# A change to a kernel

A Trainium2 kernel in raw Bass. Each change is traced through the code before it is run; then its result is given, and at the end why.

## The inputs

From the reference program:

~~~python
D_MODEL = 1024
BATCH = 1
SEQ = 128
DEPTH = 2
DEC_BATCH = 1
DEC_SEQ = 256
PAST_LEN = 128
GRID_W = 64
CHUNK = 128
Q_BLOCK = 128
SGU_GROUPS = 4
SGU_WIDTH = 256
MLA_HEADS = 4
MLA_Q_LORA = 256
MLA_KV_LORA = 128
MLA_NOPE = 64
MLA_ROPE = 32
MLA_V = 64
NA_HEADS = 4
NA_HEAD_DIM = 64
NA_WIN_ROWS = 8
NA_WIN_COLS = 16
DIFF_HEADS = 4
DIFF_QK_DIM = 64
DIFF_V_DIM = 2 * DIFF_QK_DIM
N_BRANCHES = 4
PEER_HEADS = 8
PEER_N_KEYS = 128
PEER_N_EXPERTS = PEER_N_KEYS * PEER_N_KEYS
PEER_KEY_DIM = 256
PEER_TOPK = 16
PEER_TOKEN_BLOCK = 128
ROPE_THETA = 10000.0
LN_EPS = 1e-6
NEG_BIG = -1e30
DEEPNORM_ALPHA = (2 * DEPTH) ** 0.25
DEEPNORM_BETA = (8 * DEPTH) ** -0.25
SPLITS = (SGU_WIDTH, SGU_WIDTH,
          MLA_Q_LORA, MLA_KV_LORA, MLA_ROPE,
          NA_HEADS * NA_HEAD_DIM, NA_HEADS * NA_HEAD_DIM, NA_HEADS * NA_HEAD_DIM,
          DIFF_HEADS * 2 * DIFF_QK_DIM, DIFF_HEADS * 2 * DIFF_QK_DIM, DIFF_HEADS * DIFF_V_DIM)
IN_WIDTH = sum(SPLITS)
~~~

The reference program's inputs, by name, type and shape:

~~~text
x_prompt: float32 [1, 128, 1024]
x_sample: float32 [1, 256, 1024]
cache_mla_ckv: float32 [1, 2, 128, 128]
cache_mla_krope: float32 [1, 2, 128, 32]
cache_na_k: float32 [1, 2, 128, 4, 64]
cache_na_v: float32 [1, 2, 128, 4, 64]
cache_diff_k: float32 [1, 2, 128, 4, 128]
cache_diff_v: float32 [1, 2, 128, 4, 128]
c: float32 [1, 1024]
c_ctx: float32 [1024]
w_mod: float32 [2, 1024, 6144]
b_mod: float32 [2, 6144]
w_in: float32 [2, 1024, 3232]
sgu_norm_g: float32 [2, 256]
sgu_w: float32 [2, 4, 128, 128]
sgu_b: float32 [2, 4, 128]
mla_q_norm_g: float32 [2, 256]
mla_w_uq: float32 [2, 256, 384]
mla_kv_norm_g: float32 [2, 128]
mla_w_ukv: float32 [2, 128, 512]
na_rpb: float32 [2, 4, 15, 31]
diff_lambda_q1: float32 [2, 64]
diff_lambda_k1: float32 [2, 64]
diff_lambda_q2: float32 [2, 64]
diff_lambda_k2: float32 [2, 64]
diff_norm_g: float32 [2, 128]
w_branch_a: float32 [2, 256, 1024]
w_branch_b: float32 [2, 256, 1024]
w_branch_c: float32 [2, 256, 1024]
w_branch_d: float32 [2, 512, 1024]
w_gate: float32 [2, 1024, 4096]
b_gate: float32 [2, 4096]
w_out: float32 [2, 1024, 1024]
ln1_g: float32 [2, 1024]
ln1_b: float32 [2, 1024]
peer_w_q: float32 [2, 1024, 2048]
peer_subkeys: float32 [2, 8, 2, 128, 128]
peer_u: float32 [2, 16384, 1024]
peer_v: float32 [2, 16384, 1024]
ln2_g: float32 [2, 1024]
ln2_b: float32 [2, 1024]
~~~

## The kernel

This version passes the check below. Parts that the changes do not touch are left out, as marked.

~~~python
from contextlib import ExitStack
import math
import numpy as np
import concourse.bass as bass
from concourse import mybir
F32 = mybir.dt.float32
I32 = mybir.dt.int32
U32 = mybir.dt.uint32
ALU = mybir.AluOpType
ACT = mybir.ActivationFunctionType
AX = mybir.AxisListType
P = 128
D = 1024
KD = D // P
DEPTH = 2
NT = 3
GRID_W = 64
EPS = 1e-6
ALPHA = (2 * DEPTH) ** 0.25
HEADS = 4
NOPE, ROPE, MV = 64, 32, 64
MQK = NOPE + ROPE
NA_D = 64
DQK, DV = 64, 128
PH, TOPK, NKEYS = 8, 16, 128
NEXP = NKEYS * NKEYS
KSEL = PH * TOPK
NEG_BIG = -1e30
LOWEST = -3.0e38
IN_W = 3232
AU, AV, CQ, CKV, KR, NQ, NK, NV, DQ, DK, DVO = 0, 256, 512, 768, 896, 928, 1184, 1440, 1696, 2208, 2720
C_CKV, C_KR, C_NK, C_NV, C_DK, C_DV, C_W = 0, 128, 160, 416, 672, 1184, 1696
OUT_A, OUT_B, OUT_C, OUT_D = 0, 256, 512, 768
# ... lines 34 to 36 left out
W_SLOT = 4 * 512
W_RING = 3
TT_FIRST = [0, 3, 7, 11]
B_NQ, B_NK, B_DQ, B_DK, TT_BLOCKS = 3, 5, 7, 11, 15
TT_SRC = [[CQ, CQ + 128, CKV], [NQ, NQ + 128, NK, NK + 128],
          [DQ + 128 * i for i in range(4)], [DK + 128 * i for i in range(4)]]
TT_CACHE = {0: [(2, C_CKV)], 1: [(2, C_NK), (3, C_NK + 128)], 3: [(i, C_DK + 128 * i) for i in range(4)]}
BRANCH_K = [2, 2, 2, 4]
HEAD_LAG = 2
P_BUFS = 6
S_UQ, S_UKV, S_SW, S_W = 0, 768, 1280, 1792
STAGES = [(0, (1, 2)), (0, (0,)), (1, (1, 2)), (1, (0,))]
LATENT, CONTEXT = (0, 2), (1, 3)
EXPERT_TILES = [(0, 1), (0, 2), (0, 0), (1, 1), (1, 2), (1, 0)]
TILE_NO = {lt: n for n, lt in enumerate(EXPERT_TILES)}
PAIR = 2
STEPS = KSEL // PAIR
ALL_STEPS = STEPS * len(EXPERT_TILES)
ALL_EXPERTS = PAIR * ALL_STEPS
LAG_GELU, LAG_WTS, LAG_DIAG, LAG_SUM = 1, 2, 3, 4
V_LAG = 6
SMALL = 8
TIGHT = 2
U_SMALL, V_SMALL, U_MORE, V_MORE = 4, 7, 5, 3
RINGS = U_SMALL + V_SMALL
MORE_AT = 15232
SHARE = [4, 4, 2, 4, 4, 4]
def by_vector(e):
    k, every = e % KSEL, SHARE[e // KSEL]
    return k >= 8 and k % every == every - 1
SUM_NO, _sums = [], {True: 0, False: 0}
for _e in range(ALL_EXPERTS):
    SUM_NO.append(_sums[by_vector(_e)])
    _sums[by_vector(_e)] += 1
def sums_before(e, vector):
    return sum(by_vector(i) == vector for i in range(e))
def row_slots(small, more, first_small, first_more):
    slot, use, before, last = [], [], [], {}
    for e in range(ALL_EXPERTS):
        n, k = e // KSEL, e % KSEL
        names = [first_small + i for i in range(small)] + ([first_more + i for i in range(more)] if n != TIGHT else [])
        s = names[k % len(names)]
        slot.append(s)
        use.append(1 + sum(1 for x in slot[:-1] if x == s))
        before.append(last.get(s))
        last[s] = e
    return slot, use, before
U_SLOT, U_USE, U_BEFORE = row_slots(U_SMALL, U_MORE, 0, RINGS)
V_SLOT, V_USE, V_BEFORE = row_slots(V_SMALL, V_MORE, U_SMALL, RINGS + U_MORE)
M_BANKS = 6
HEAD_GROUPS = 2
HG = PH // HEAD_GROUPS
TOPK_PIECES = 15
BEST_PIECE = 11
def spread(ap, axis, n):
    shape = list(ap.shape)
    shape[axis] = n
    return ap.broadcast_to(shape)
def heads_of(m):
    return [(i, kind, h) for kind in "BCD" for i in range(len(STAGES[m][1])) for h in range(HEADS)]
def head_step(m, w):
    heads = heads_of(m)
    scores = [("s", m, w, n) for n in range(2 if heads[w][1] == "D" else 1)] if w < len(heads) else []
    pt = [("pt", m, w - HEAD_LAG)] if 0 <= w - HEAD_LAG < len(heads) else []
    o = [("o", m, w - HEAD_LAG - 1)] if w > HEAD_LAG else []
    return scores, pt + o
# ... lines 103 to 115 left out
def gates_first(m):
    return [("gate", m, 0, n) for n in range(4)]
def middle_order(m):
    heads = heads_of(m)
    per = len(heads) // 3
    for w in range(len(heads) + HEAD_LAG + 1):
# ... lines 122 to 124 left out
        if i == 0:
# ... lines 126 to 129 left out
            for n, x in enumerate(late):
                share[wait + n * (steps - wait) // len(late)].append(x)
        yield from scores
        yield from share[i]
        yield from rest
def mod_stage(l, j):
    return 0 if l == 0 and j < 10 else 1
def modt(l, j):
    return ("modt", mod_stage(l, j), j, l)
def mod_items(l, parts):
    out, parts = [], list(parts)
    for n, j in enumerate(parts):
        if 4 <= j < 10:
            out += [("macc", mod_stage(l, j), j, k, l) for k in range(2)] + [modt(l, j)]
        else:
            out += [("mod", mod_stage(l, j), j, l)] + ([modt(l, parts[n - 1])] if n else [])
    return out if 4 <= parts[-1] < 10 else out + [modt(l, parts[-1])]
def stage_items(m):
    l, tiles = STAGES[m]
    T = len(tiles)
    blocks = T + (m in LATENT)
    out = [("begin", m)]
    if m == 0:
        out += mod_items(0, range(4))
    out += [("hT", m, i, q) for i in range(T) for q in range(2)]
    for j in range(7):
        out += [("proj", m, j, i) for i in range(T)]
        if m == 0 and j < 6:
            out += mod_items(0, [4 + j])
        if m == 1:
            out += [mod_items(0, (10, 11)), mod_items(1, range(4)), mod_items(1, [4]), mod_items(1, [5]), mod_items(1, [6]),
                    mod_items(1, [7]), mod_items(1, [8])][j]
    out += [("norms", m)] + gates_first(m)
    out += [("sgu", m, i) for i in range(T)]
    out += [("tt", m, i, g) for i in range(blocks) for g in range(4) if i < T or g in TT_CACHE]
    out += [("mq", m, i) for i in range(T)]
    out += [("kv", m, b) for b in range(blocks)]
    out += [("mqt", m, i) for i in range(T)]
    out += [("mkt", m, b) for b in range(blocks)]
    out += list(middle_order(m)) + [("outs", m)] + branch_items(m, 3)
    out += [("mix", m, j, i) for j in range(2) for i in range(T)]
    for i in range(T):
        out += [("ln1", m, i)] + [("h2T", m, i, q) for q in range(2)]
    out += [("h2", m, i, q) for i in range(T) for q in range(2)]
    for c in range(16):
        out.append(("pq", m, c))
        if m == 1 and c in (3, 7):
            out += mod_items(1, [9] if c == 3 else (10, 11))
    out += [("ps", m, i, q) for i in range(T) for q in range(4)]
    out += [("topk", m, i, g, n) for i in range(T) for g in range(HEAD_GROUPS) for n in range(TOPK_PIECES)]
    return out
WORK = [x for m in range(len(STAGES)) for x in stage_items(m)]
PLACE = {x: n for n, x in enumerate(WORK)}
def cost(x):
    T = len(STAGES[x[1]][1])
    return {"mod": 7, "modt": 1, "macc": 6, "hT": 1, "proj": 7, "norms": 12 * T, "gate": 1.8 * T, "sgu": 1, "tt": 1,
            "mq": 2, "kv": 1, "mqt": 1, "mkt": 1, "s": 1.5, "pt": 1, "o": 1, "ot": 1, "br": 0.6 * T, "outs": 8, "gb": 1.5,
            "mix": 7, "ln1": 9, "h2T": 2, "h2": 1, "pq": 1.8 * T, "ps": 1, "topk": 2.5}.get(x[0], 0)
def deal(first, last, steps):
    total = sum(cost(x) for x in WORK[first:last])
    out, done, n = [], 0.0, first
    for i in range(len(steps)):
        while n < last and done < total * (i + 1) / len(steps):
            done += cost(WORK[n])
            n += 1
        out.append(n)
    return out
def schedule():
    at = [0] * (ALL_STEPS + LAG_SUM)
    begin = [PLACE[("begin", m)] for m in range(4)] + [len(WORK)]
    spare = 12
    for late, early, lo, hi in ((0, 2, 0, 2 * STEPS), (2, 4, 3 * STEPS, 5 * STEPS)):
        body = range(lo, hi - spare)
        for n, place in zip(body, deal(PLACE[("topk", late, 0, 1, 2)], begin[early], body)):
            at[n] = place
        for n in range(hi - spare, hi + LAG_SUM):
            at[n] = begin[early]
    body = range(2 * STEPS + LAG_SUM, 3 * STEPS)
    for n, place in zip(body, deal(begin[2], PLACE[("topk", 2, 0, 0, 0)], body)):
        at[n] = place
    for n in range(5 * STEPS + LAG_SUM, ALL_STEPS + LAG_SUM):
        at[n] = len(WORK)
    assert at == sorted(at)
    return at
def finish_items(n):
    return [("fsum", n)] + [("fg", n, q) for q in range(2)] + [("fin", n)] + [("fl", n, q) for q in range(4)]
def program():
    at, g, out = schedule(), 0, []
    for place in range(len(WORK) + 1):
        while g < len(at) and at[g] <= place:
            out.append(("step", g))
            if g >= STEPS and g % STEPS == LAG_SUM - 1:
                out += finish_items(g // STEPS - 1)
            g += 1
        out += WORK[place:place + 1]
    return out
PROGRAM = program()
EXPERT_WORK = ("step", "fsum", "fg", "fin", "fl")
FIXED_BY = {"proj": "a", "gate": "a", "sgu": "v", "mq": "v", "kv": "a", "mqt": "v", "mkt": "a", "pt": "a", "ot": "a",
            "gb": "a", "o": "v", "br": "v", "mix": "v", "fg": "a", "fl": "v"}
def evacuator(x):
    kind = x[0]
    if kind in ("hT", "h2T", "h2", "ps"):
        return "av"[x[3] % 2]
    if kind == "pq":
        return "av"[x[2] % 2]
    if kind in ("mod", "modt"):
        return "v" if x[2] < 10 else "a"
    if kind == "tt":
        return "v" if x[3] == 0 else "a"
    if kind == "s":
# ... lines 241 to 243 left out
NO_PSUM = ("begin", "macc", "norms", "outs", "ln1_rows", "ln1", "topk", "step", "fsum", "fin")
ITEMS = [x for x in PROGRAM if x[0] not in NO_PSUM]
INDEX = {x: n for n, x in enumerate(ITEMS)}
EVAC_BY = [evacuator(x) for x in ITEMS]
EVAC_COUNT = []
# ... lines 249 to 252 left out
ROWS = [x[1:] for x in WORK if x[0] == "s"]
ROW_NO = {x: n for n, x in enumerate(ROWS)}
LOCAL = {x: n - ROW_NO[(x[0], 0, 0)] for n, x in enumerate(ROWS)}
D_HEADS = [x for x in ROWS if heads_of(x[0])[x[1]][1] == "D" and x[2] == 0]
C_HEADS = [x for x in ROWS if heads_of(x[0])[x[1]][1] == "C" and x[0] in LATENT]
SLOTS = []
# ... lines 259 to 278 left out
SLOT_OF = {s: n for n, s in enumerate(SLOTS)}
def last_item(s):
    m, T = s[1], len(STAGES[s[1]][1])
    if s[0] == "mod":
        return ("modt" if 4 <= s[3] < 10 else "mod", m, s[3], s[2])
    if s[0] == "in":
        return ("proj", m, s[2], T - 1)
    if s[0] == "small":
        return ("kv", m, T - 1 + (m in LATENT))
    if s[0] == "gate":
        return ("gate", m, s[2], 4 * s[3] + 3)
    if s[0] == "branch":
        return ("br", m, s[2], 4 * s[3] + 3)
    if s[0] == "out":
        return ("mix", m, s[2], T - 1)
    if s[0] == "pq":
        return ("pq", m, 4 * s[2] + 3)
    return ("ps", m, T - 1, 3)
PACK = ([("mod", j, k) for j in range(12) for k in range(2)] + [("in", j, k) for j in range(7) for k in range(2)] + [("small",)]
# ... lines 298 to 300 left out
PACK_OF = {s: n for n, s in enumerate(PACK)}
def slot_width(s):
    if s[0] == "small":
        return S_W
    if s[0] == "branch":
        return BRANCH_K[s[2]] * 512
    if s[0] == "in":
        return 4 * min(512, IN_W - 512 * s[2])
    return W_SLOT
class Views:
    def __init__(self, work, words, T):
# ... lines 312 to 314 left out
        at = [0]
        def take(n):
            at[0] += n
            return at[0] - n
        def region(o, n):
            assert o + n <= words
            return work[:, o:o + n]
        self.T, self.N, self.blocks = T, N, blocks
        self.hT = region(take(KD * N), KD * N).rearrange("p (k n) -> p k n", k=KD)
# ... lines 324 to 339 left out
        so = take(4 * N)
        self.sg = region(so, 4 * N).rearrange("p (n q) -> p n q", n=4)
        if latent:
            outT = [to, to + 2 * N, to + B_NQ * keys, to + B_DQ * keys]
            assert 4 * N <= 3 * keys
            self.modacc = region(so, 1024).rearrange("p (c n) -> p c n", c=2)
            self.nbs = region(take(768), 768).rearrange("p (r n) -> p r n", r=2)
            self.turn = self.nbs.rearrange("p r n -> p (r n)")
            extra = take(2 * 384)
# ... lines 349 to 369 left out
        self.S = [region(end + 2048 * i, 2048).rearrange("p (c n) -> p c n", c=16) for i in range(T)]
# ... lines 371 to 379 left out
M_WORDS = 25952
def build(nc, a, outs):
    with ExitStack() as ctx:
        def sb(name, words, dt=F32):
            return ctx.enter_context(nc.sbuf_tensor(name, [P, words], dt))
        def sem(name):
            return ctx.enter_context(nc.semaphore(name))
# ... lines 387 to 405 left out
        wts = sb("wts", SMALL)
        ring = sb("ring", RINGS * D)
        psum = ctx.enter_context(nc.psum_tensor("psum", [P, 8, 512], F32))
# ... lines 409 to 411 left out
        VIEW = [by_size[len(tiles)] for _, tiles in STAGES]
        def row(s):
            return ring[:, s * D:(s + 1) * D] if s < RINGS else work[:, MORE_AT + (s - RINGS) * D:MORE_AT + (s - RINGS + 1) * D]
        def h2_of(t):
            return h2a[:, :] if t == 0 else by_size[2].h2[:, t - 1, :]
# ... lines 417 to 423 left out
        macc_ready, xn_ready, norms_ready, new_ready, kb_ready = (
            sem(n) for n in ("macc_ready", "xn_ready", "norms_ready", "new_ready", "kb_ready"))
# ... lines 426 to 428 left out
        outs_ready, merge_done, x_ready = sem("outs_ready"), sem("merge_done"), sem("x_ready")
        best_ready, gate_exp, experts_ready = sem("best_ready"), sem("gate_exp"), sem("experts_ready")
        got = [sem(f"got{i}") for i in range(RINGS + U_MORE + V_MORE)]
        dots_ready, gelu_ready, wts_ready, diags_made, rows_added, rows_acc = (
            sem(n) for n in ("dots_ready", "gelu_ready", "wts_ready", "diags_made", "rows_added", "rows_acc"))
        sums_ready, sums_free = sem("sums_ready"), sem("sums_free")
        def bank(name):
            return psum[:, INDEX[name] % M_BANKS, :]
        def full(eng, name):
            eng.wait_ge(psum_full, INDEX[name] + 1)
        def evacuated(eng, name):
            n = INDEX[name]
            eng.wait_ge({"v": dve_evac, "a": act_evac, "p": probs_ready}[EVAC_BY[n]], probs_count(name) if EVAC_BY[n] == "p" else EVAC_COUNT[n])
        def probs_count(name):
            return ROW_NO[name[1:]] + 1
        def all_evacuated(eng, names_):
            for who in "va":
                last = [n for n in names_ if EVAC_BY[INDEX[n]] == who]
                if last:
                    evacuated(eng, max(last, key=lambda n: INDEX[n]))
        def key_blocks(m):
            return list(range(VIEW[m].blocks))
        with nc.Block() as block:
# ... lines 452 to 478 left out
            def _(pe):
                pe.wait_ge(setup_loaded, 16 * 7)
                pe.wait_ge(silu_done, 1)
                def slot(s, k):
                    n = SLOT_OF[s]
                    pe.wait_ge(w_ready[n % W_RING], 16 * (n // W_RING + 1))
                    base, width = n % W_RING * W_SLOT, slot_width(s)
                    return wring[:, base:base + width].rearrange("p (k n) -> p k n", k=k)
                def room(name):
                    if INDEX[name] >= M_BANKS:
                        evacuated(pe, ITEMS[INDEX[name] - M_BANKS])
                    return bank(name)
# ... lines 491 to 505 left out
                def expert_work(it):
# ... lines 507 to 509 left out
                    elif kind == "fsum":
                        pe.wait_ge(rows_acc, sums_before(KSEL * (n + 1), True))
                        for q in range(2):
                            last = nc.tensor.matmul(psum[:, 6 + q, :], ident, acc[:, 512 * q:512 * (q + 1)], start=False, stop=True)
# ... lines 514 to 525 left out
                for it in PROGRAM:
# ... lines 527 to 532 left out
                    T, N = v.T, v.N
# ... lines 534 to 541 left out
                    elif kind == "modt":
                        j = it[2]
                        out = room(it)
                        if j < 4 or j >= 10:
                            evacuated(pe, ("mod", m, j, it[3]))
                        else:
                            pe.wait_ge(macc_ready, 6 * it[3] + j - 3)
                        for n in range(4):
                            if j < 4 or j >= 10:
                                last = nc.tensor.transpose(out[:, 2 * n:2 * n + 2], v.modacc[0:2, j % 2, n * P:(n + 1) * P], ident[0:2, 0:2])
                            else:
                                for c in range(2):
# ... lines 554 to 556 left out
                    elif kind in ("hT", "h2T"):
                        i, q = it[2:]
                        out = room(it)
                        pe.wait_ge(xn_ready, 2 * sum(len(t_) for _, t_ in STAGES[:m]) + (T if kind == "h2T" else 0) + i + 1)
                        for k in range(4):
                            last = nc.tensor.transpose(out[:, k * P:(k + 1) * P], v.xn[:, i, (4 * q + k) * P:(4 * q + k + 1) * P], ident)
# ... lines 563 to 612 left out
                    elif kind == "gb":
                        q = it[2]
                        out = room(it)
                        if m in LATENT:
                            evacuated(pe, modt(l, 9))
                        c = min(tiles[0], 1)
                        for k in range(4):
                            last = nc.tensor.matmul(out[:, k * P:(k + 1) * P], spread(modT[l][:, 16 + 4 * q + k, c:c + 1], 1, P), ident,
# ... lines 621 to 650 left out
                    elif kind == "kv":
# ... lines 652 to 654 left out
                        nc.tensor.matmul(out, v.TT[:, 2, b * P:(b + 1) * P], small[:, S_UKV:S_UKV + 512],
                                         start=True, stop=True).then_inc(psum_full, 1)
                    elif kind == "mqt":
                        i = it[2]
# ... lines 659 to 762 left out
            def _(act):
                act.wait_ge(setup_loaded, 16 * 7)
                nc.scalar.activation(silu, silu, ACT.Silu).then_inc(silu_done, 1)
                def taken(ins):
                    return ins.then_inc(act_evac, 1)
                sq, psq = [0], [0]
                def square_roots(width, scale):
                    sq[0] += 1
                    act.wait_ge(sq_in, sq[0])
                    nc.scalar.activation(stat[:, 16:16 + width], stat[:, 0:width], ACT.Sqrt,
                                         bias=consts[:, K_EPS:K_EPS + 1], scale=scale).then_inc(sq_out, 1)
                def expert_step(g):
                    p = g - LAG_GELU
                    if 0 <= p < ALL_STEPS:
                        act.wait_ge(dots_ready, PAIR * (p + 1))
                        s = PAIR * p % SMALL
                        nc.scalar.activation(acts[:, s:s + PAIR], dots[:, s:s + PAIR], ACT.Gelu).then_inc(gelu_ready, 1)
                    p = g - LAG_DIAG
                    if 0 <= p < ALL_STEPS:
                        act.wait_ge(wts_ready, p + 1)
                        for e in range(PAIR * p, PAIR * (p + 1)):
# ... lines 784 to 786 left out
                            if d >= SMALL:
                                act.wait_ge(rows_added, d - SMALL + 1)
                            nc.scalar.activation(wdiag[:, d % SMALL, :], ident, ACT.Identity, scale=wts[:, e % SMALL:e % SMALL + 1])\
                                .then_inc(diags_made, 1)
# ... lines 791 to 804 left out
                def shift_scale(it, sh, sc):
                    kind, m, i, q = it
                    l, tiles = STAGES[m]
                    c = min(tiles[0], 1)
                    full(act, it)
                    if m in LATENT:
                        evacuated(act, modt(l, 3 if kind == "hT" else 9))
                    for k in range(4):
                        n = 4 * q + k
                        last = nc.scalar.activation(VIEW[m].hT[:, n, i * P:(i + 1) * P], bank(it)[:, k * P:(k + 1) * P], ACT.Identity,
                                                    bias=modT[l][:, sh + n, c:c + 1], scale=modT[l][:, sc + n, c:c + 1])
                    taken(last)
                for it in PROGRAM:
# ... lines 818 to 822 left out
                    l, tiles = STAGES[m]
                    T, N = v.T, v.N
                    if kind == "begin":
                        if m in LATENT:
                            if m:
                                act.wait_ge(x_ready, 2)
                                full(act, ("ps", m - 1, 0, 3))
                            act.dma_start(rows[:, :], a["rows"][l:l + 1, 0:R_L1G].broadcast_to([P, R_L1G])).then_inc(rows_in, 16)
                            act.dma_start(v.cache, a["cache"][l]).then_inc(cache_in, 16)
                            act.dma_start(v.bias.rearrange("p t h n -> p (t h n)"), a["rpb"][l]).then_inc(bias_in, 16)
                        square_roots(T, 1.0)
                    elif kind in ("hT", "h2T"):
# ... lines 835 to 838 left out
                        if it[3]:
                            full(act, modt(it[3], 9))
                        taken(nc.scalar.copy(v.modacc[0:2, it[2] % 2, :], bank(it)[0:2, :]))
                    elif kind == "modt" and it[2] >= 10:
                        full(act, it)
                        j = it[2]
                        l_ = it[3]
# ... lines 846 to 853 left out
                        taken(nc.scalar.activation(v.proj[:, i, 512 * j:512 * j + width], bank(it)[:, 0:width], ACT.Gelu if j == 0 else ACT.Copy))
                    elif kind == "norms":
                        square_roots(3 * T, 1.0)
                        if m in LATENT:
                            act.wait_ge(lam_in, l + 1)
                            nc.scalar.activation(stat[:, 48:50], stat[:, 46:48], ACT.Exp).then_inc(lam_out, 1)
                        else:
                            act.wait_ge(new_ready, l + 1)
                            for n, (c, width) in enumerate([(CKV, 128), (KR, 32), (NK, 256), (NV, 256), (DK, 512), (DVO, 512)]):
                                act.dma_start(outs[2 + n][l], v.proj[:, 0, c:c + width]).then_inc(stored, 16)
                    elif kind == "gate":
# ... lines 865 to 870 left out
                            evacuated(act, ("br", m, 0, i - 4))
                        elif i == 0:
                            act.wait_ge(cols_ready, DEPTH)
                            if m in LATENT:
                                evacuated(act, modt(l, 9))
                        taken(nc.scalar.activation(v.sg[:, n % 4, :], bank(it)[:, 0:N], ACT.Tanh, scale=0.5,
                                                   bias=cols[:, l, C_BG + i:C_BG + i + 1]))
                    elif kind == "tt" and it[3]:
# ... lines 879 to 947 left out
            def _(dve):
                dve.wait_ge(setup_loaded, 16 * 7)
                steps = [0]
                def step(ins):
                    steps[0] += 1
                    ins.then_inc(dve_step, 1)
                def sync():
                    dve.wait_ge(dve_step, steps[0])
                def link(ins):
                    step(ins)
                    sync()
                def taken(ins):
                    return ins.then_inc(dve_evac, 1)
                sq, psq = [0], [0]
                def roots(width):
                    sync()
                    sq[0] += 1
                    dve.sem_inc(sq_in, 1)
                    dve.wait_ge(sq_out, sq[0])
                    link(nc.vector.reciprocal(stat[:, 32:32 + width], stat[:, 16:16 + width]))
                bn = stat[:, 160:256]
                def mean_var(slot_, src, width):
                    nb = (width + 511) // 512
                    part = bn[:, 12 * (slot_ % 3):12 * (slot_ % 3) + 6 * nb]
                    for i in range(nb):
                        step(nc.vector.bn_stats(part[:, 6 * i:6 * i + 6], src[:, i * (width // nb):(i + 1) * (width // nb)]))
                    sync()
                    link(nc.vector.bn_aggr(bn[:, 36 + 2 * slot_:38 + 2 * slot_], part))
                    step(nc.vector.tensor_copy(stat[:, slot_:slot_ + 1], bn[:, 37 + 2 * slot_:38 + 2 * slot_]))
                def expert_step(g):
                    if g < ALL_STEPS:
# ... lines 979 to 983 left out
                        for e in range(PAIR * g, PAIR * (g + 1)):
                            u = row(U_SLOT[e])
                            dve.wait_ge(got[U_SLOT[e]], 16 * U_USE[e])
                            nc.vector.tensor_tensor_reduce(u, u, h2_of(t), 1.0, 0.0, ALU.mult, ALU.add,
                                                           dots[:, e % SMALL:e % SMALL + 1]).then_inc(dots_ready, 1)
                    p = g - LAG_WTS
                    if 0 <= p < ALL_STEPS:
                        e = PAIR * p
                        s, tk = e % SMALL, EXPERT_TILES[e // KSEL][1] * KSEL + e % KSEL
                        dve.wait_ge(gelu_ready, p + 1)
                        if e >= SMALL:
                            dve.wait_ge(diags_made, sums_before(e - SMALL + PAIR, False))
                        nc.vector.tensor_tensor(wts[:, s:s + PAIR], acts[:, s:s + PAIR], gates[:, tk:tk + PAIR], ALU.mult).then_inc(wts_ready, 1)
                        for e in range(PAIR * p, PAIR * (p + 1)):
                            if by_vector(e):
                                add_row(e)
                def add_row(e):
                    n, w, v_row = e // KSEL, wts[:, e % SMALL:e % SMALL + 1], row(V_SLOT[e])
                    dve.wait_ge(wts_ready, e // PAIR + 1)
                    dve.wait_ge(got[V_SLOT[e]], 16 * V_USE[e])
                    if SUM_NO[e] == sums_before(KSEL * n, True):
                        if n:
                            dve.wait_ge(sums_ready, n)
                        ins = nc.vector.tensor_scalar(acc[:, :], v_row, w, None, ALU.mult)
                    else:
                        dve.wait_ge(rows_acc, SUM_NO[e])
                        ins = nc.vector.scalar_tensor_tensor(out=acc[:, :], in0=v_row, scalar=w, in1=acc[:, :], op0=ALU.mult, op1=ALU.add)
                    ins.then_inc(rows_acc, 1)
                def expert_work(it):
                    kind, n = it[0:2]
# ... lines 1014 to 1051 left out
                def normalised(m, i, k):
                    nc.vector.tensor_scalar(VIEW[m].xn[:, i, :], x[:, STAGES[m][1][i], :], bn[:, 36 + 2 * k:37 + 2 * k], stat[:, 32 + k:33 + k],
                                            ALU.subtract, ALU.mult).then_inc(xn_ready, 1)
                def shift_scale(it, sh, sc):
                    kind, m, i, q = it
                    l, tiles = STAGES[m]
                    c = min(tiles[0], 1)
                    full(dve, it)
                    if m in LATENT:
                        evacuated(dve, modt(l, 3 if kind == "hT" else 9))
                    for k in range(4):
                        n = 4 + k
                        last = nc.vector.tensor_scalar(VIEW[m].hT[:, n, i * P:(i + 1) * P], bank(it)[:, k * P:(k + 1) * P],
                                                       modT[l][:, sc + n, c:c + 1], modT[l][:, sh + n, c:c + 1], ALU.mult, ALU.add)
                    taken(last)
# ... lines 1067 to 1086 left out
                def rotate(dst, src, t, groups, half, kc, ks, hold):
                    cs = spread(consts[:, kc + (t - 1) * half:kc + t * half].unsqueeze(1), 1, groups)
                    sn = spread(consts[:, ks + (t - 1) * half:ks + t * half].unsqueeze(1), 1, groups)
                    x1, x2 = src[:, :, 0:half], src[:, :, half:2 * half]
                    bufs = [hold[:, i * groups * half:(i + 1) * groups * half].rearrange("p (g n) -> p g n", g=groups) for i in range(4)]
                    for b_, (u, w) in zip(bufs, [(x1, cs), (x2, sn), (x2, cs), (x1, sn)]):
                        step(nc.vector.tensor_tensor(b_, u, w, ALU.mult))
                    sync()
                    step(nc.vector.tensor_tensor(dst[:, :, 0:half], bufs[0], bufs[1], ALU.subtract))
                    return nc.vector.tensor_tensor(dst[:, :, half:2 * half], bufs[2], bufs[3], ALU.add)
                def norms(m):
                    v, (l, tiles) = VIEW[m], STAGES[m]
                    T = v.T
# ... lines 1100 to 1107 left out
                                                                scalar=bn[:, 36 + 2 * n:37 + 2 * n],
                                                                in1=bn[:, 37 + 2 * n:38 + 2 * n], op0=ALU.mult, op1=ALU.add))
                    roots(3 * T)
                    if m in LATENT:
                        dve.wait_ge(rows_in, 16 * (l + 1))
                    for i in range(T):
                        av = v.proj[:, i, AV:AV + 256]
# ... lines 1115 to 1131 left out
                            kr = v.proj[:, i, KR:KR + 32].rearrange("p (g n) -> p g n", g=1)
                            link(rotate(kr, kr, t, 1, 16, K_C16, K_S16, v.hold))
                    dve.sem_inc(norms_ready, 1)
                    if m in LATENT:
                        for i in range(2):
                            q1 = rows[:, R_LAM + 128 * i:R_LAM + 128 * i + 64]
                            k1 = rows[:, R_LAM + 128 * i + 64:R_LAM + 128 * i + 128]
# ... lines 1139 to 1147 left out
                def ln1(m, i):
                    v, (l, tiles) = VIEW[m], STAGES[m]
                    xt = x[:, tiles[i], :]
                    if i == 0:
                        dve.wait_ge(ln1_in, 16 * (m + 1))
                    mean_var(0, xt, D)
                    roots(1)
                    link(nc.vector.scalar_tensor_tensor(out=xt, in0=xt, scalar=bn[:, 36:37], in1=v.ln1[:, 0:D], op0=ALU.subtract, op1=ALU.mult))
                    link(nc.vector.scalar_tensor_tensor(out=xt, in0=xt, scalar=stat[:, 32:33], in1=v.ln1[:, D:2 * D], op0=ALU.mult, op1=ALU.add))
                    mean_var(0, xt, D)
                    roots(1)
                    normalised(m, i, 0)
# ... lines 1160 to 1179 left out
                def top_experts(m, i, g):
# ... lines 1181 to 1221 left out
                    link(nc.vector.tensor_scalar(selA, selA, cols[:, l, C_LO:C_LO + 1], None, ALU.add))
                    nc.vector.tensor_copy(experts[:, t * KSEL + n0:t * KSEL + n0 + HG * TOPK], selA).then_inc(experts_ready, 1)
                    dve.wait_ge(gate_exp, HEAD_GROUPS * TILE_NO[(l, t)] + g + 1)
                    link(nc.vector.tensor_reduce(stat[:, 0:HG], gt, AX.X, ALU.add))
                    link(nc.vector.reciprocal(stat[:, 32:32 + HG], stat[:, 0:HG]))
# ... lines 1227 to 1236 left out
                for it in PROGRAM:
# ... lines 1238 to 1243 left out
                    T, N = v.T, v.N
                    if kind == "begin":
                        if l:
                            dve.wait_ge(x_ready, max(TILE_NO[(l - 1, t)] for t in tiles) + 1)
                        for i in range(T):
                            mean_var(i, x[:, tiles[i], :], D)
# ... lines 1250 to 1252 left out
                    elif kind == "mod" and it[2] < 10:
                        full(dve, it)
                        if it[2] > 1:
                            full(dve, modt(it[3], it[2] - 2))
                        elif it[3]:
                            full(dve, modt(0, 10 + it[2]))
                        taken(nc.vector.tensor_copy(v.modacc[0:2, it[2] % 2, :], bank(it)[0:2, :]))
                    elif kind == "modt" and it[2] < 10:
                        j, l_ = it[2:]
                        full(dve, it)
                        taken(nc.vector.tensor_tensor(modT[l_][:, 4 * j:4 * j + 4, :], bank(it)[:, 0:8].rearrange("p (n c) -> p n c", c=2),
# ... lines 1264 to 1417 left out
            def _(pool):
                pool.wait_ge(setup_loaded, 16 * 7)
                def ask(table, e, slot):
                    at = EXPERT_TILES[e // KSEL][1] * KSEL + e % KSEL
                    index = bass.IndirectOffsetOnAxis(ap=experts[:, at:at + 1], axis=0)
                    pool.indirect_dma_start(row(slot), None, a[table], index).then_inc(got[slot], 16)
                def ask_v(e):
                    b = V_BEFORE[e]
                    if b is not None:
                        pool.wait_ge(rows_acc if by_vector(b) else rows_added, SUM_NO[b] + 1)
                    ask("peer_v", e, V_SLOT[e])
                v_next = 0
                for e in range(ALL_EXPERTS):
                    if e % (HG * TOPK) == 0:
                        if e == KSEL * (TIGHT + 1):
                            for v_next in range(v_next, e):
                                ask_v(v_next)
                            v_next = e
# ... lines 1436 to 1444 left out
_OUTS = [(1, 128, 1024), (1, 256, 1024), (2, 128, 128), (2, 128, 32), (2, 128, 256), (2, 128, 256), (2, 128, 512), (2, 128, 512)]
_SHAPES = [(1, 128, 1024), (1, 256, 1024), (1, 2, 128, 128), (1, 2, 128, 32), (1, 2, 128, 4, 64), (1, 2, 128, 4, 64),
           (1, 2, 128, 4, 128), (1, 2, 128, 4, 128)]
def shape_constants():
# ... lines 1449 to 1454 left out
    c[:, K_MA:K_MA + 256] = np.tile(np.where(inside, 0.0, NEG_BIG), (2, 4))
# ... lines 1456 to 1469 left out
    def put(key, block):
        pack[:, PACK_OF[key], :, 0:block.shape[-1]] = block
    def rows_of(w, col, width, k0, nk):
        block = w[:, k0 * P:(k0 + nk) * P, col:col + width].reshape(DEPTH, nk, P, width)
        return block.transpose(0, 2, 1, 3).reshape(DEPTH, P, nk * width)
# ... lines 1475 to 1512 left out
def kernel(**inputs):
    import concourse.bacc as _bacc
    from concourse.bass_utils import run_bass_kernel_spmd as _run
    nc = _bacc.Bacc("TRN2", target_bir_lowering=False, num_devices=1)
    arrays = {f"in_{n}": w for n, w in layouts({k: np.asarray(w) for k, w in inputs.items()}).items()}
    a = {n[3:]: nc.dram_tensor(n, w.shape, F32, kind="ExternalInput").ap() for n, w in arrays.items()}
    outs = [nc.dram_tensor(f"out_{i}", s, F32, kind="ExternalOutput").ap() for i, s in enumerate(_OUTS)]
    build(nc, a, outs)
    r = _run(nc, [arrays], core_ids=[0])
    return tuple(r.results[0][f"out_{i}"].reshape(s) for i, s in enumerate(_SHAPES))
~~~

## The check

Each version is built for the chip and then run in the instruction-level simulator with its race detector on. The run must end, and the outputs must be finite and agree with the reference within bounds. A version can fail by a data race, a semaphore race, a deadlock, NaN or inf, wrong values, a read of memory that it has not written, or a refusal by the build. The simulator fills memory that was never written with NaN and refuses most reads of bytes that still belong to an earlier tile.

## Change 1, to the kernel above

~~~diff
--- before.py
+++ after.py
@@ -45,9 +45,9 @@
 HEAD_LAG = 2
 P_BUFS = 6
 S_UQ, S_UKV, S_SW, S_W = 0, 768, 1280, 1792
-STAGES = [(0, (1, 2)), (0, (0,)), (1, (1, 2)), (1, (0,))]
-LATENT, CONTEXT = (0, 2), (1, 3)
-EXPERT_TILES = [(0, 1), (0, 2), (0, 0), (1, 1), (1, 2), (1, 0)]
+STAGES = [(0, (0,)), (0, (1, 2)), (1, (0,)), (1, (1, 2))]
+LATENT, CONTEXT = (1, 3), (0, 2)
+EXPERT_TILES = [(0, 0), (0, 1), (0, 2), (1, 0), (1, 1), (1, 2)]
 TILE_NO = {lt: n for n, lt in enumerate(EXPERT_TILES)}
 PAIR = 2
 STEPS = KSEL // PAIR
@@ -56,14 +56,14 @@
 LAG_GELU, LAG_WTS, LAG_DIAG, LAG_SUM = 1, 2, 3, 4
 V_LAG = 6
 SMALL = 8
-TIGHT = 2
+TIGHT = (0, 3)
 U_SMALL, V_SMALL, U_MORE, V_MORE = 4, 7, 5, 3
 RINGS = U_SMALL + V_SMALL
 MORE_AT = 15232
-SHARE = [4, 4, 2, 4, 4, 4]
+SHARE = [2, 4, 4, 2, 4, 4]
 def by_vector(e):
     k, every = e % KSEL, SHARE[e // KSEL]
-    return k >= 8 and k % every == every - 1
+    return k >= 2 * LAG_SUM and k % every == every - 1
 SUM_NO, _sums = [], {True: 0, False: 0}
 for _e in range(ALL_EXPERTS):
     SUM_NO.append(_sums[by_vector(_e)])
@@ -74,7 +74,7 @@
     slot, use, before, last = [], [], [], {}
     for e in range(ALL_EXPERTS):
         n, k = e // KSEL, e % KSEL
-        names = [first_small + i for i in range(small)] + ([first_more + i for i in range(more)] if n != TIGHT else [])
+        names = [first_small + i for i in range(small)] + ([first_more + i for i in range(more)] if n not in TIGHT else [])
         s = names[k % len(names)]
         slot.append(s)
         use.append(1 + sum(1 for x in slot[:-1] if x == s))
@@ -132,33 +132,32 @@
         yield from scores
         yield from share[i]
         yield from rest
-def mod_stage(l, j):
-    return 0 if l == 0 and j < 10 else 1
+def mod_stage(l):
+    return CONTEXT[l]
 def modt(l, j):
-    return ("modt", mod_stage(l, j), j, l)
+    return ("modt", mod_stage(l), j, l)
+def mod_by_vector(l, j):
+    return 4 <= j < (12 if l == 0 else 10)
 def mod_items(l, parts):
     out, parts = [], list(parts)
     for n, j in enumerate(parts):
-        if 4 <= j < 10:
-            out += [("macc", mod_stage(l, j), j, k, l) for k in range(2)] + [modt(l, j)]
+        if mod_by_vector(l, j):
+            out += [("macc", mod_stage(l), j, k, l) for k in range(2)] + [modt(l, j)]
         else:
-            out += [("mod", mod_stage(l, j), j, l)] + ([modt(l, parts[n - 1])] if n else [])
-    return out if 4 <= parts[-1] < 10 else out + [modt(l, parts[-1])]
+            out += [("mod", mod_stage(l), j, l)] + ([modt(l, parts[n - 1])] if n else [])
+    return out if mod_by_vector(l, parts[-1]) else out + [modt(l, parts[-1])]
 def stage_items(m):
     l, tiles = STAGES[m]
     T = len(tiles)
     blocks = T + (m in LATENT)
     out = [("begin", m)]
-    if m == 0:
-        out += mod_items(0, range(4))
+    if m in CONTEXT:
+        out += mod_items(l, range(4))
     out += [("hT", m, i, q) for i in range(T) for q in range(2)]
     for j in range(7):
         out += [("proj", m, j, i) for i in range(T)]
-        if m == 0 and j < 6:
-            out += mod_items(0, [4 + j])
-        if m == 1:
-            out += [mod_items(0, (10, 11)), mod_items(1, range(4)), mod_items(1, [4]), mod_items(1, [5]), mod_items(1, [6]),
-                    mod_items(1, [7]), mod_items(1, [8])][j]
+        if m in CONTEXT and j < 6:
+            out += mod_items(l, [4 + j])
     out += [("norms", m)] + gates_first(m)
     out += [("sgu", m, i) for i in range(T)]
     out += [("tt", m, i, g) for i in range(blocks) for g in range(4) if i < T or g in TT_CACHE]
@@ -173,8 +172,8 @@
     out += [("h2", m, i, q) for i in range(T) for q in range(2)]
     for c in range(16):
         out.append(("pq", m, c))
-        if m == 1 and c in (3, 7):
-            out += mod_items(1, [9] if c == 3 else (10, 11))
+        if m in CONTEXT and c == 3:
+            out += mod_items(l, [10]) + mod_items(l, [11])
     out += [("ps", m, i, q) for i in range(T) for q in range(4)]
     out += [("topk", m, i, g, n) for i in range(T) for g in range(HEAD_GROUPS) for n in range(TOPK_PIECES)]
     return out
@@ -198,17 +197,21 @@
     at = [0] * (ALL_STEPS + LAG_SUM)
     begin = [PLACE[("begin", m)] for m in range(4)] + [len(WORK)]
     spare = 12
-    for late, early, lo, hi in ((0, 2, 0, 2 * STEPS), (2, 4, 3 * STEPS, 5 * STEPS)):
-        body = range(lo, hi - spare)
-        for n, place in zip(body, deal(PLACE[("topk", late, 0, 1, 2)], begin[early], body)):
+    for m in CONTEXT:
+        lo = STEPS * TILE_NO[(STAGES[m][0], 0)]
+        start = LAG_SUM if m else 0
+        body = range(lo + start, lo + STEPS)
+        first = begin[m + 1] if m else PLACE[("topk", m, 0, 1, 2)]
+        for n in range(lo, lo + start):
+            at[n] = begin[m + 1]
+        for n, place in zip(body, deal(first, PLACE[("topk", m + 1, 0, 0, 0)], body)):
             at[n] = place
-        for n in range(hi - spare, hi + LAG_SUM):
-            at[n] = begin[early]
-    body = range(2 * STEPS + LAG_SUM, 3 * STEPS)
-    for n, place in zip(body, deal(begin[2], PLACE[("topk", 2, 0, 0, 0)], body)):
-        at[n] = place
-    for n in range(5 * STEPS + LAG_SUM, ALL_STEPS + LAG_SUM):
-        at[n] = len(WORK)
+        first, last = PLACE[("topk", m + 1, 0, 1, 2)], begin[min(m + 3, 4)]
+        body = range(lo + STEPS, lo + 3 * STEPS - spare if m == 0 else lo + STEPS + 20)
+        for n, place in zip(body, deal(first, last, body)):
+            at[n] = place
+        for n in range(body.stop, lo + 3 * STEPS + LAG_SUM):
+            at[n] = last
     assert at == sorted(at)
     return at
 def finish_items(n):
@@ -234,7 +237,7 @@
     if kind == "pq":
         return "av"[x[2] % 2]
     if kind in ("mod", "modt"):
-        return "v" if x[2] < 10 else "a"
+        return "v" if x[2] < 10 or mod_by_vector(x[3], x[2]) else "a"
     if kind == "tt":
         return "v" if x[3] == 0 else "a"
     if kind == "s":
@@ -280,7 +283,7 @@
 def last_item(s):
     m, T = s[1], len(STAGES[s[1]][1])
     if s[0] == "mod":
-        return ("modt" if 4 <= s[3] < 10 else "mod", m, s[3], s[2])
+        return ("modt" if mod_by_vector(s[2], s[3]) else "mod", m, s[3], s[2])
     if s[0] == "in":
         return ("proj", m, s[2], T - 1)
     if s[0] == "small":
@@ -342,7 +345,6 @@
         if latent:
             outT = [to, to + 2 * N, to + B_NQ * keys, to + B_DQ * keys]
             assert 4 * N <= 3 * keys
-            self.modacc = region(so, 1024).rearrange("p (c n) -> p c n", c=2)
             self.nbs = region(take(768), 768).rearrange("p (r n) -> p r n", r=2)
             self.turn = self.nbs.rearrange("p r n -> p (r n)")
             extra = take(2 * 384)
@@ -542,12 +544,13 @@
                     elif kind == "modt":
                         j = it[2]
                         out = room(it)
-                        if j < 4 or j >= 10:
+                        by_vector_ = mod_by_vector(it[3], j)
+                        if not by_vector_:
                             evacuated(pe, ("mod", m, j, it[3]))
                         else:
-                            pe.wait_ge(macc_ready, 6 * it[3] + j - 3)
+                            pe.wait_ge(macc_ready, 8 * it[3] + j - 3)
                         for n in range(4):
-                            if j < 4 or j >= 10:
+                            if not by_vector_:
                                 last = nc.tensor.transpose(out[:, 2 * n:2 * n + 2], v.modacc[0:2, j % 2, n * P:(n + 1) * P], ident[0:2, 0:2])
                             else:
                                 for c in range(2):
@@ -613,8 +616,7 @@
                     elif kind == "gb":
                         q = it[2]
                         out = room(it)
-                        if m in LATENT:
-                            evacuated(pe, modt(l, 9))
+                        evacuated(pe, modt(l, 9))
                         c = min(tiles[0], 1)
                         for k in range(4):
                             last = nc.tensor.matmul(out[:, k * P:(k + 1) * P], spread(modT[l][:, 16 + 4 * q + k, c:c + 1], 1, P), ident,
@@ -807,8 +809,7 @@
                     l, tiles = STAGES[m]
                     c = min(tiles[0], 1)
                     full(act, it)
-                    if m in LATENT:
-                        evacuated(act, modt(l, 3 if kind == "hT" else 9))
+                    evacuated(act, modt(l, 3 if kind == "hT" else 9))
                     for k in range(4):
                         n = 4 * q + k
                         last = nc.scalar.activation(VIEW[m].hT[:, n, i * P:(i + 1) * P], bank(it)[:, k * P:(k + 1) * P], ACT.Identity,
@@ -823,11 +824,13 @@
                     l, tiles = STAGES[m]
                     T, N = v.T, v.N
                     if kind == "begin":
-                        if m in LATENT:
-                            if m:
-                                act.wait_ge(x_ready, 2)
-                                full(act, ("ps", m - 1, 0, 3))
+                        if m:
+                            full(act, ("ps", m - 1, len(STAGES[m - 1][1]) - 1, 3))
+                        if m in CONTEXT:
                             act.dma_start(rows[:, :], a["rows"][l:l + 1, 0:R_L1G].broadcast_to([P, R_L1G])).then_inc(rows_in, 16)
+                        else:
+                            if l:
+                                act.wait_ge(x_ready, 3)
                             act.dma_start(v.cache, a["cache"][l]).then_inc(cache_in, 16)
                             act.dma_start(v.bias.rearrange("p t h n -> p (t h n)"), a["rpb"][l]).then_inc(bias_in, 16)
                         square_roots(T, 1.0)
@@ -839,7 +842,7 @@
                         if it[3]:
                             full(act, modt(it[3], 9))
                         taken(nc.scalar.copy(v.modacc[0:2, it[2] % 2, :], bank(it)[0:2, :]))
-                    elif kind == "modt" and it[2] >= 10:
+                    elif kind == "modt" and EVAC_BY[INDEX[it]] == "a":
                         full(act, it)
                         j = it[2]
                         l_ = it[3]
@@ -854,10 +857,9 @@
                         taken(nc.scalar.activation(v.proj[:, i, 512 * j:512 * j + width], bank(it)[:, 0:width], ACT.Gelu if j == 0 else ACT.Copy))
                     elif kind == "norms":
                         square_roots(3 * T, 1.0)
-                        if m in LATENT:
+                        if m in CONTEXT:
                             act.wait_ge(lam_in, l + 1)
                             nc.scalar.activation(stat[:, 48:50], stat[:, 46:48], ACT.Exp).then_inc(lam_out, 1)
-                        else:
                             act.wait_ge(new_ready, l + 1)
                             for n, (c, width) in enumerate([(CKV, 128), (KR, 32), (NK, 256), (NV, 256), (DK, 512), (DVO, 512)]):
                                 act.dma_start(outs[2 + n][l], v.proj[:, 0, c:c + width]).then_inc(stored, 16)
@@ -871,8 +873,7 @@
                             evacuated(act, ("br", m, 0, i - 4))
                         elif i == 0:
                             act.wait_ge(cols_ready, DEPTH)
-                            if m in LATENT:
-                                evacuated(act, modt(l, 9))
+                            evacuated(act, modt(l, 9))
                         taken(nc.scalar.activation(v.sg[:, n % 4, :], bank(it)[:, 0:N], ACT.Tanh, scale=0.5,
                                                    bias=cols[:, l, C_BG + i:C_BG + i + 1]))
                     elif kind == "tt" and it[3]:
@@ -993,7 +994,11 @@
                         dve.wait_ge(gelu_ready, p + 1)
                         if e >= SMALL:
                             dve.wait_ge(diags_made, sums_before(e - SMALL + PAIR, False))
+                        if e >= SMALL and sums_before(e - SMALL + PAIR, True):
+                            dve.wait_ge(rows_acc, sums_before(e - SMALL + PAIR, True))
                         nc.vector.tensor_tensor(wts[:, s:s + PAIR], acts[:, s:s + PAIR], gates[:, tk:tk + PAIR], ALU.mult).then_inc(wts_ready, 1)
+                    p = g - LAG_SUM
+                    if 0 <= p < ALL_STEPS:
                         for e in range(PAIR * p, PAIR * (p + 1)):
                             if by_vector(e):
                                 add_row(e)
@@ -1057,8 +1062,7 @@
                     l, tiles = STAGES[m]
                     c = min(tiles[0], 1)
                     full(dve, it)
-                    if m in LATENT:
-                        evacuated(dve, modt(l, 3 if kind == "hT" else 9))
+                    evacuated(dve, modt(l, 3 if kind == "hT" else 9))
                     for k in range(4):
                         n = 4 + k
                         last = nc.vector.tensor_scalar(VIEW[m].hT[:, n, i * P:(i + 1) * P], bank(it)[:, k * P:(k + 1) * P],
@@ -1108,7 +1112,7 @@
                                                                 scalar=bn[:, 36 + 2 * n:37 + 2 * n],
                                                                 in1=bn[:, 37 + 2 * n:38 + 2 * n], op0=ALU.mult, op1=ALU.add))
                     roots(3 * T)
-                    if m in LATENT:
+                    if m in CONTEXT:
                         dve.wait_ge(rows_in, 16 * (l + 1))
                     for i in range(T):
                         av = v.proj[:, i, AV:AV + 256]
@@ -1132,7 +1136,7 @@
                             kr = v.proj[:, i, KR:KR + 32].rearrange("p (g n) -> p g n", g=1)
                             link(rotate(kr, kr, t, 1, 16, K_C16, K_S16, v.hold))
                     dve.sem_inc(norms_ready, 1)
-                    if m in LATENT:
+                    if m in CONTEXT:
                         for i in range(2):
                             q1 = rows[:, R_LAM + 128 * i:R_LAM + 128 * i + 64]
                             k1 = rows[:, R_LAM + 128 * i + 64:R_LAM + 128 * i + 128]
@@ -1255,9 +1259,9 @@
                         if it[2] > 1:
                             full(dve, modt(it[3], it[2] - 2))
                         elif it[3]:
-                            full(dve, modt(0, 10 + it[2]))
+                            full(dve, modt(0, 11))
                         taken(nc.vector.tensor_copy(v.modacc[0:2, it[2] % 2, :], bank(it)[0:2, :]))
-                    elif kind == "modt" and it[2] < 10:
+                    elif kind == "modt" and EVAC_BY[INDEX[it]] == "v":
                         j, l_ = it[2:]
                         full(dve, it)
                         taken(nc.vector.tensor_tensor(modT[l_][:, 4 * j:4 * j + 4, :], bank(it)[:, 0:8].rearrange("p (n c) -> p n c", c=2),
@@ -1429,7 +1433,7 @@
                 v_next = 0
                 for e in range(ALL_EXPERTS):
                     if e % (HG * TOPK) == 0:
-                        if e == KSEL * (TIGHT + 1):
+                        if e % KSEL == 0 and e // KSEL - 1 in TIGHT:
                             for v_next in range(v_next, e):
                                 ask_v(v_next)
                             v_next = e
~~~

### Trace

1. Hunks in order.
- `STAGES`, `LATENT`, `CONTEXT`, `EXPERT_TILES`: the context stage now comes first in each layer.
- `TIGHT = (0, 3)`, `SHARE`, `by_vector`, `row_slots`: which expert tiles avoid the `work` rows from `MORE_AT` on, and how many rows the vector engine sums.
- `mod_stage`, `mod_by_vector`, `mod_items`, `stage_items`: modulation runs in stages 0 and 2; layer 0 takes j = 4..11 as products.
- `schedule`: new step placement.
- `evacuator`, `last_item`: follow `mod_by_vector`.
- `Views`: the latent `modacc` is gone.
- PE `modt` (`macc_ready` count), `gb`, both `shift_scale`: waits on `modt` become unconditional.
- ACT `begin`, `modt`, `norms`, `gate`: `rows`, lam and cache loads move between stages.
- DVE `expert_step`: `add_row` moves to `LAG_SUM`, with a new `rows_acc` wait.
- DVE `norms`, `mod`, `modt`: conditions move.
- Pool: the V flush runs at two boundaries.

2. `by_vector` and `row_slots`. `2 * LAG_SUM` is 8, so the threshold is unchanged. `n not in TIGHT` confines tiles 0 and 3 to U slots 0-3 and V slots 4-10; tiles 1, 2, 4 and 5 also use slots 11-18, words 15232 to 23424 of `work`.

3. Does a latent stage overlap a tile that uses those words? The tight tiles must be the ones running during stages 1 and 3. For m=0, steps 0..63 are dealt up to `("topk", 1, 0, 0, 0)`: tile 0 runs with stage 1. For m=2, `lo` = 192 and steps 196..255 run with stage 3: tile 3. Tiles 1 and 2 run with stage 2, a context stage, the same kind of overlap as before. At stage 3, ACT waits `x_ready` 3, so the row gathers of tiles 1 and 2 have been consumed before the cache and bias load.

4. Does `schedule` fill every entry in order? Steps 0-63, then 64-179 dealt to `begin[3]`, then 180-195 at `begin[3]`. For m=2: 192-195 at `begin[3]` again, 196-255 dealt, 256-275 dealt to the end, 276-387 at `len(WORK)`. That makes 388 = ALL_STEPS + 4. The second body starts at `topk(m+1,0,1,2)`, past the place where the first ended, so the assert holds.

5. Can the `x_ready` waits hang? DVE at stage 2 waits for 1. Tile 0's finish follows step 67. From step 64 the deal first works through 13 + 30 `topk` items, cost 107, before `begin[2]`; four of 116 shares of a total near 600 is about 21. The finish therefore comes earlier. Stage 3 waits for 3: step 195 has place `begin[3]`, and its finish is emitted before that item. Both are reachable.

6. Are expert indices overwritten early? Stage 2's `topk` rewrites tile 0's columns after `x_ready` 1; stage 3's rewrites tiles 1 and 2 after 3. `TILE_NO` matches the `topk` order 0,1,2,3,4,5, which `gate_exp` counts by.

7. Modulation. `mod_stage` gives stage 0 or 2, and `VIEW` is shared by size, so stages 0 and 2 use the context view. Who defines `modacc` there? Before the change, layer 1's `mod` items already ran in context stage 1 through `v.modacc`; its definition is in lines left out. Whether it shares words with `xn`, now that `mod` 0-3 precede `hT`, cannot be read.

8. `macc_ready`: layer 0 j=4 gives 1, j=11 gives 8; layer 1 j=4 gives 9, j=9 gives 14. Layer 0 has eight products, so the counts run on. The producer, `mod_products`, is left out.

9. Can `modt` be handled twice or not at all? For (l=0, j=10) `evacuator` returns "v", and DVE tests `EVAC_BY == "v"`; for (l=1, j=10) it is "a", which ACT takes. Each has exactly one owner. `mod` 10 and 11 exist only for l=1, where ACT waits `modt(1, 9)`. DVE's first `mod` of layer 1 waits `full(dve, modt(0, 11))`, emitted in stage 0. The unconditional waits on `modt(l, 3)` and `modt(l, 9)` also name items placed before their users: j 0..3 before `hT`, 4..9 among the projections.

10. `wts` slots. `add_row` for p now runs at g = p+4, while the write that reuses its slot is for p+4, at g = p+6. For e = 16 the new wait covers `sums_before(10, True)`: tile 0 has k = 9 as its only vector row there, so 1. That `add_row` (p = 4) was issued at g = 8 and the write comes at g = 10. Ordered, and already issued.

11. `acc`: the first vector row of tile 1 comes at g of at least 72, after `fsum` of tile 0 at step 67; it waits `sums_ready`. `fsum` waits `sums_before(128, True)`, whose last row, e = 127 (p = 63), is added at g = 67, before it. Closed.

12. Does the later `add_row` starve Pool at e = 128? `ask_v(126)` waits for row 119, odd, hence vector: p = 59, g = 63, whose U rows 126 and 127 are already asked. `ask_v(127)` waits for row 120, added by PE at step 64, which needs a diagonal made at ACT step 63; no U row of tile 1 is involved. e = 512 is the same shape: row 504, PE step 256. In mid-tile, V(e) needs the sum of e-7, at an earlier step. No cycle shows.

13. `norms`. ACT waits `lam_in` l+1 in stages 0 and 2; DVE's lam block moved to the same stages. ACT then waits `new_ready`; its increment is in lines left out. `rows` is loaded in stages 0 and 2. For stage 2, the previous readers ended by `full(act, ("ps", 1, 1, 3))`, because that PE item depends through `h2T` on `xn`, written after `norms` and `outs`.

14. ACT `begin` at m=1: `v.cache` and `v.bias` are loaded after `full(act, ("ps", 0, 0, 3))` only. The earlier kernel's latent reload waited `x_ready` 2, which also implied that the context `topk` had ended. Do these words meet the context's `S`? DVE may still be in `topk(0,0,1,*)` here, though ACT's own exponent item follows `best_ready`. The offsets of `cache`, `bias` and the context `S` are in lines left out. The context stage fits below 15232, since it shares time with the extra rows, and the old `x_ready` wait fits cache and bias lying above. No overlap is shown.

15. Other latent writes at m=1 by ACT follow PE's `hT`, which waits `xn_ready` from DVE after its `topk`, so they are ordered.

16. Nothing printed breaks. The riskiest new access is the cache load at stage 1 against the tail of context `topk`; the printed line that comes closest to closing it is `full(act, ("ps", m - 1, len(STAGES[m - 1][1]) - 1, 3))`, with the layout unseen. At stage 3 `act.wait_ge(x_ready, 3)` closes the extra rows. Were it to fail, a data race there would be likeliest. The forecast is a pass.

Verdict before the run: it passes the check (chance of passing: 70 in 100).

### Result

The version passed the check.

## Why change 1 passed

A near version failed with a data race:

~~~text
RaceCondition: Single-core race (core 0)
WRITE(wts) without proper synchronization with prior op READ(wts) which is DVE instruction #1539, but this WRITE is only synchronized with DVE instructions through #1537.
Prior Instruction I-14673 : DVE TensorScalarPtr wait:S[rows_acc]>=62 out=[dt.float32@acc_set:[[1024, 128], [1, 1024]]] in=[dt.float32@work_set+22400:[[25952, 128], [1, 1024]], dt.float32@wts_set+3:[[8, 128], [1, 1]], dt.float32@acc_set:[[1024, 128], [1, 1024]]] op0=AluOpType.mult reverse0=False op1=AluOpType.add reverse1=False apply_transpose=False is_tensor_scalar_addr=False is_scalar_tensor_tensor=True is_tensor_tensor_scan=False negate_second_output=False  update:S[rows_acc]++1
[cut]
~~~

From that version to this one:

~~~diff
--- before.py
+++ after.py
@@ -207,5 +207,5 @@
         for n, place in zip(body, deal(first, PLACE[("topk", m + 1, 0, 0, 0)], body)):
             at[n] = place
-        first, last = PLACE[("topk", m + 1, 0, 1, 2)], begin[m + 2]
+        first, last = PLACE[("topk", m + 1, 0, 1, 2)], begin[min(m + 3, 4)]
         body = range(lo + STEPS, lo + 3 * STEPS - spare if m == 0 else lo + STEPS + 20)
         for n, place in zip(body, deal(first, last, body)):
@@ -995,4 +995,6 @@
                         if e >= SMALL:
                             dve.wait_ge(diags_made, sums_before(e - SMALL + PAIR, False))
+                        if e >= SMALL and sums_before(e - SMALL + PAIR, True):
+                            dve.wait_ge(rows_acc, sums_before(e - SMALL + PAIR, True))
                         nc.vector.tensor_tensor(wts[:, s:s + PAIR], acts[:, s:s + PAIR], gates[:, tk:tk + PAIR], ALU.mult).then_inc(wts_ready, 1)
                     p = g - LAG_SUM
~~~

The riskiest spot is `wts`, an 8-slot ring. `add_row` moved to `p = g - LAG_SUM`, so a vector row reads its weight two steps before the slot's next write. What holds it is `dve.wait_ge(rows_acc, sums_before(e - SMALL + PAIR, True))`.

The near version lacks this wait. The other hunk only moves stage 2's work among the steps of tiles 1 and 2; it adds no wait on `wts`. The message fits e = 147: `rows_acc` >= 62 is `SUM_NO[147]` (60 rows in tile 0, then k = 11 and 15), `wts_set+3` is 147 % 8, and `work_set+22400` is the third extra V row. That row is added at g = 77. The printed part of the message does not identify the writing instruction; likely it is the pair at e = 154, at g = 79. The next vector row, 151, waits for 63 only later in that same step. With the new wait, e = 154 needs `sums_before(148, True)` = 63, reached when row 147 completes.

In the kernel before the change `add_row` ran at `LAG_WTS`. With one vector row in four, the next row's own `rows_acc` wait came two steps later, ahead of the overwrite four steps later. The move removed that protection.

The rule, from the message: for the race detector, issue order on DVE does not order a write behind an earlier read. The Trainium skill (VectorE: DVE Perf Modes) warns of this only for a same-engine read after write. The fault on a chip is not run.

The trace in hindsight. Step 10 decided it: it found the two-step gap and the `rows_acc` wait that covers it, though not the older chain through the next row's wait.

Step 12 is false beyond the tight tiles: "In mid-tile, V(e) needs the sum of e-7". Tiles 1, 2, 4 and 5 have 7 + 3 = 10 V slots, so there it is e-10; the conclusion stands.

Steps 7, 8 and 14 rested on left-out lines (the context `modacc`, `mod_products`, the `cache`, `bias` and `S` offsets). Step 14 added a guess about the layout. The pass settles these doubts for the simulator only. Step 16 ranked the cache load as riskiest, while the near version broke at `wts`.

To carry over. When a read of a ring slot is moved to a later step on the same engine, recount which wait still falls between it and the slot's next write; a chain of waits on later rows may now come after that write.
